# A change to a kernel

A Trainium2 kernel in raw Bass. Each change is traced through the code before it is run; then its result is given, and at the end why.

## The inputs

From the reference program:

~~~python
D_MODEL = 1024
BATCH = 1
SEQ = 512
DEPTH = 1
GDN_HEADS = 8
GDN_DK = 128
GDN_DV = 128
GDN_CONV = 4
GDN_CHUNK = 64
DSA_HEADS = 8
DSA_KV_HEADS = 2
DSA_DH = 128
IDX_HEADS = 8
IDX_DIM = 64
TOPK_MAX = 256
Q_BLOCK = 128
D_FF = 2816
FFN_CONV = 3
EPS = 1e-6
GDN_QK_W = GDN_HEADS * GDN_DK
GDN_V_W = GDN_HEADS * GDN_DV
GDN_CONV_CH = 2 * GDN_QK_W + GDN_V_W
DSA_Q_W = DSA_HEADS * DSA_DH
DSA_KV_W = DSA_KV_HEADS * DSA_DH
IDX_Q_W = IDX_HEADS * IDX_DIM
IN_SPLITS = (GDN_CONV_CH, GDN_V_W, GDN_HEADS, GDN_HEADS,
             DSA_Q_W, DSA_KV_W, DSA_KV_W, IDX_Q_W, IDX_DIM, IDX_HEADS,
             D_MODEL, D_MODEL)
N_IN = GDN_CONV_CH + GDN_V_W + 2 * GDN_HEADS + DSA_Q_W + 2 * DSA_KV_W + IDX_Q_W + IDX_DIM + IDX_HEADS + 2 * D_MODEL
DEPTH_2 = 2
N_A = DEPTH_2 // 2
N_B = DEPTH_2 - N_A
RMS_EPS = 1e-6
FOX_HEADS = 16
FOX_HEAD_DIM = D_MODEL // FOX_HEADS
FOX_WIDTH = FOX_HEADS * FOX_HEAD_DIM
MLA_HEADS = 16
MLA_NOPE = 64
MLA_ROPE = 32
MLA_V = 64
def setup_inputs(seed=0):
    out = dict(first_inputs(seed))
    for name, value in second_inputs(seed + 1).items():
        if name != "x":
            out[name + "_2"] = value
    return out
def setup_inputs(seed=0):
    import zlib
    import numpy as np
    out = dict(_drawn_inputs(seed))
    spreads = {}
    factors = {'gdn_norm_g': 6.115,
     'idx_k_norm_g': 5.148,
     'branch_gate_b': 8.0,
     'norm2_g': 3.099,
     'ffn_conv_b': 2.92,
     'attn_norm_2': 4.992,
     'ffn_norm_2': 2.843,
     'kv_norm_2': 8.0,
     'ckv_norm_2': 8.0,
     'cq_norm_2': 8.0,
     'final_norm_2': 2.79}
    for name, (base, spread) in spreads.items():
        noise = np.random.default_rng([zlib.crc32(name.encode()), seed]).standard_normal(out[name].shape)
        drawn = base * np.exp(spread * noise) if base else spread * noise
        out[name] = __import__('jax').numpy.asarray(drawn.astype(out[name].dtype))
    for name, factor in factors.items():
        out[name] = (out[name] * factor).astype(out[name].dtype)
    return out
~~~

## The kernel

This version passes the check below. Parts that the changes do not touch are left out, as marked.

~~~python
from contextlib import ExitStack
import numpy as np
import concourse.bass as bass
from concourse import mybir
F32 = mybir.dt.float32
F32R = mybir.dt.float32r
BF16 = mybir.dt.bfloat16
I32 = mybir.dt.int32
ACT = mybir.ActivationFunctionType
ALU = mybir.AluOpType
AX = mybir.AxisListType.X
P = 128
# ... lines 13 to 15 left out
DT = D // P
# ... lines 17 to 19 left out
GH = 8
# ... lines 21 to 29 left out
SEGS = [("misc", 1, 8), ("gk", 8, 8), ("gq", 8, 8), ("gv", 8, 8), ("zga", 16, 8),
# ... lines 31 to 36 left out
BASE, KT, CNT = {}, {}, {}
_n = 0
for _name, _c, _k in SEGS:
    BASE[_name], CNT[_name], KT[_name] = _n, _c, _k
    _n += _c
PANELS = _n
KT_OF = [k for _, c, k in SEGS for _ in range(c)]
# ... lines 44 to 65 left out
XR, YR, YH, SQ, NROW, NTMP, NHI = {}, {}, {}, {}, {}, {}, {}
# ... lines 67 to 70 left out
    NROW[_name], NTMP[_name], NHI[_name] = _row, _tmp, _hi
# ... lines 72 to 86 left out
def build(nc, I, out):
    with ExitStack() as ctx:
# ... lines 89 to 93 left out
        xh, xl = sb("xh", [P, DT, T], F32R), sb("xl", [P, DT, T], F32R)
        yh = sb("yh", [P, DT, T], F32R)
        yh_at = nc.sbuf_base - 4 * DT * T
        yl = sb("yl", [P, DT, T], F32R)
# ... lines 98 to 106 left out
        rrow = sb("rrow", [P, T])
# ... lines 108 to 116 left out
        pb = [ctx.enter_context(nc.psum_tensor(f"bank{i}", [P, T], F32)) for i in range(8)]
# ... lines 118 to 152 left out
        n_ms, n_ev, n_pw, n_dg, n_row = (sem("norm_" + n) for n in ("sums", "mean", "rsqrt", "diag", "row"))
        n_tmp, n_hi = sem("norm_scaled"), sem("norm_hi")
        f_ready, gate_mul = sem("qkv_silu"), sem("gate_multiplied")
        gate_silu, prod_done, yh_done = sem("gate_silu"), sem("products_gated"), sem("y_hi")
        s_out = sem("stored")
        block = ctx.enter_context(nc.Block())
        def wait(eng, s, v, base=0):
            if isinstance(v, int) and v <= 0:
                return
            eng.wait_ge(s, v + base if base else v)
# ... lines 163 to 170 left out
        def load(sp, seg, after=None):
# ... lines 172 to 179 left out
        def split_hi(act, n, half, par, kt):
            act.wait_ge(w_raw[par], (half + 1) * 16)
            cols = slice(0, kt * P)
            if n in PARTED:
                act.wait_ge(p_mm, PARTED.index(n) + 1)
                act.activation(wh[:, par, 0:CUT * P], raw[:, par, 0:CUT * P], ACT.Copy).then_inc(p_hi, 1)
                cols = slice(CUT * P, kt * P)
            wait(act, mm_done, n - 1)
            act.activation(wh[:, par, cols], raw[:, par, cols], ACT.Copy).then_inc(w_hi, 1)
        def split_lo(dve, n, half, par, kt):
            dve.wait_ge(w_hi, n + 1)
            cols = slice(CUT * P if n in PARTED else 0, kt * P)
            dve.tensor_tensor(wl[:, par, cols], raw[:, par, cols], wh[:, par, cols].bitcast(F32),
                              ALU.subtract).then_inc(w_lo, 1)
# ... lines 194 to 267 left out
        def slice_k(pe, n, par, k, kt, hi, lo, tile0, free=None):
            weights_ready(pe, n, k)
            if k == 0:
                wait(pe, out_free, n - 1 if free is None else free)
            w, x, bank = B(k), tile0 + k, pb[par]
            pe.matmul(bank[:, :], wh[:, par, w], hi[:, x, :], start=(k == 0), stop=False)
            pe.matmul(bank[:, :], wh[:, par, w], lo[:, x, :], start=False, stop=False)
            last = pe.matmul(bank[:, :], wl[:, par, w], hi[:, x, :], start=False, stop=(k == kt - 1))
            if k == kt - 1:
                last.then_inc(mm_done, 1)
            elif k == CUT - 1 and n + 2 in PARTED:
                last.then_inc(p_mm, 1)
# ... lines 280 to 286 left out
        def sum_squares(pool, name, cnt):
            for t in range(cnt):
                m = SQ[name] + t
                pool.wait_ge(sq_done, m + 1)
                if t == 0:
                    wait(pool, n_ms, NROW[name])
# ... lines 293 to 296 left out
        def row_of(pe, bank):
            for b in range(NB):
                m = pe.matmul(bank[:, B(b)], rowT[:, b:b + 1].broadcast_to([P, P]), ident, start=True, stop=True)
            return m
# ... lines 301 to 309 left out
        def norm_pe_row(pe, name):
            if name == "final1":
                pe.wait_ge(n_dg, 1)
                pe.matmul(pb[6][:, :], ones, diag[:, :], start=True, stop=True).then_inc(n_row, 1)
                return
            pe.wait_ge(n_pw, NROW[name] + 1)
            row_of(pe, pb[6]).then_inc(n_row, 1)
        def norm_dve(dve, name, src, dim, gain, between=None):
            cnt, dst, own = NORMS[name]
            if own:
# ... lines 320 to 324 left out
                dve.wait_ge(n_row, n)
# ... lines 326 to 335 left out
        def norm_act(act, name):
# ... lines 337 to 339 left out
            for t in range(cnt):
                act.wait_ge(n_tmp, NTMP[name] + t + 1)
                act.activation(hi[:, t0 + t, :], tmpb[:, t % 2, :], ACT.Copy).then_inc(n_hi, 1)
# ... lines 343 to 345 left out
        def late_hi(act, name, t, src, gain=None):
            hi, _, _, _, t0 = late_place(name)
            act.activation(tile_of(hi, t + t0 if t0 else t), src, ACT.Copy, scale=V(gain or name, t)).then_inc(n_hi, 1)
        def late_lo(dve, name, t, src, gain=None):
# ... lines 350 to 354 left out
            dve.scalar_tensor_tensor(out=tile_of(lo, tt), in0=src, scalar=V(gain or name, t),
                                     in1=tile_of(hi, tt).bitcast(F32), op0=ALU.mult, op1=ALU.subtract).then_inc(rdy, 1)
        def late_pe(pe, name):
            return {(0, 4): lambda: norm_pe(pe, name, row=False), (0, 7): lambda: norm_pe_row(pe, name)}
        def late_pool(pool, name):
            pool.wait_ge(n_ev, NROW[name] + 1)
# ... lines 361 to 365 left out
        def late_row(dve, name, dst):
            dve.wait_ge(n_row, NROW[name] + 1)
# ... lines 368 to 406 left out
        def copy_out(eng, dst, off=0):
            def post(n, t, q, r, bank):
# ... lines 409 to 411 left out
                eng.activation(tile_of(dst, t + off if off else t), bank[:, :], ACT.Copy).then_inc(out_free, 1)
# ... lines 413 to 431 left out
        def hidden_dve(dve, l, ch, norm=None):
            first, _ = PAIRS[ch]
            side = {0: 0, 1: FT}
            def post(n, t, q, r, bank):
# ... lines 436 to 444 left out
                dve.tensor_tensor(scaled, bank[:, :], rrow[:, :], ALU.mult).then_inc(out_free, 1)
# ... lines 446 to 457 left out
        def hidden_act(act, l, ch):
            first, cnt = PAIRS[ch]
            def product_hi(q):
                act.wait_ge(prod_done, q + (HIDDEN_BEFORE[l] + first + 1))
                act.activation(tile_of(yh, q), pr, ACT.Copy).then_inc(yh_done, 1)
# ... lines 463 to 476 left out
        def hidden_pool(pool, l, ch):
            first, cnt = PAIRS[ch]
            def body(q):
                pool.wait_ge(yh_done, q + (YH[l] + first + 1))
                pool.tensor_tensor(tile_of(yl, q), pr, tile_of(yh, q).bitcast(F32), ALU.subtract).then_inc(y_ready, 1)
# ... lines 482 to 513 left out
        ALONE = 5
        ZGA = BASE["zga"]
        PAIR0 = [ZGA + ALONE, ZGA + ALONE + 2, ZGA + ALONE + 5, ZGA + ALONE + 8]
# ... lines 517 to 633 left out
        def conv_act(act):
            for m in range(ZGA + ALONE):
                split_hi(act, m + 2, (m + 2) // 2, m % 2, 8)
                if m == 0:
                    act.wait_ge(mm_done, 1)
                    act.activation(misc, pb[0][:, :], ACT.Copy).then_inc(out_free, 1)
# ... lines 640 to 686 left out
                if m in (11, 19):
                    act.wait_ge(g_cr, 1 + (m == 19))
                    act.activation(rowsR[0:8, 2 * (m == 19), :], pb[6][0:8, :], ACT.Copy).then_inc(g_rh, 1)
# ... lines 690 to 701 left out
        def gate_act(act, n):
            t, second = gate_tile(n)
            act.wait_ge(mm_done, n + 1)
            if second:
                wait(act, g_gm, t - 1)
                act.activation(gtmp[t % 2], pb[n % 2][:, :], ACT.Sigmoid, bias=V("gba", t)).then_inc(out_free, 1)
            else:
                act.wait_ge(g_qk, t + 1)
                act.activation(kF[:, t, :], pb[n % 2][:, :], ACT.Silu).then_inc(out_free, 1)
# ... lines 711 to 715 left out
        def conv_dve(dve):
            for m in range(ZGA + ALONE):
# ... lines 718 to 749 left out
                three = lambda ap: ap.rearrange("p (a b) -> p a b", b=GH)
# ... lines 751 to 817 left out
        def gdn_masks(pool, i, lv):
            for s in range(2):
                wait(pool, g_y, 4 * (i - 1) + 2 * lv + s + 1)
                pool.tensor_tensor(blk(bm_[lv][s]), blk(aA[:, 2 * i + s, :]), rep(M(f"lev{LV[lv]}"), NB), ALU.mult).then_inc(g_bm, 1)
# ... lines 822 to 847 left out
        def gdn_pe(pe):
            pe.wait_ge(g_att, GH)
            pe.wait_ge(g_cons, 24)
            for i in range(GITER):
                for lv, l in enumerate(LV):
# ... lines 853 to 864 left out
                    for s in range(2):
# ... lines 866 to 870 left out
                        mm4(pe, b[2], bm_[lv][s], t0_[s]).then_inc(g_y, 1)
                    pair_fill(pe, i, 3 * lv + 1)
                    for s in range(2):
                        hd, b, n = 2 * i + s, gbanks(s), 4 * i + 2 * lv + s + 1
                        pe.wait_ge(g_ys, n)
                        if lv == 0:
# ... lines 877 to 881 left out
                    pair_fill(pe, i, 3 * lv + 2)
# ... lines 883 to 909 left out
        def gdn_act(act):
            def gate(n):
                split_hi(act, n + 2, n // 2 + 1, n % 2, 8)
                gate_act(act, n)
            for i in range(GITER):
                three = pair_panels(i) == 3
                for lv in range(2):
# ... lines 917 to 929 stand in the diff
                    act.activation(uu[s], b[2][:, :], ACT.Copy).then_inc(g_uws, 1)
                    act.wait_ge(g_uw, hd * 2 + 2)
                    wait(act, g_ot, 2 * i)
                    act.activation(ww[s], b[0][:, :], ACT.Copy, scale=-1.0).then_inc(g_uws, 1)
                gate(PAIR0[i] + three)
# ... lines 935 to 938 left out
                gate(PAIR0[i] + 1 + three)
# ... lines 940 to 946 left out
        def gdn_dve(dve):
            def gate(n):
                split_lo(dve, n + 2, n // 2 + 1, n % 2, 8)
                gate_dve(dve, n)
            for i in range(GITER):
                three = pair_panels(i) == 3
                if i > 0:
                    gdn_out(dve, i - 1)
                for lv, l in enumerate(LV):
                    for s in range(2):
                        hd, b = 2 * i + s, gbanks(s)
                        dve.wait_ge(g_z, 4 * i + 2 * lv + s + 1)
                        odd = half_of(tT[hd % 4], l, 1)
                        dve.tensor_tensor(odd, odd, packed(b[1][:, 0:256], l), ALU.subtract).then_inc(g_tu, 1)
                    if lv == 0 and three:
                        gate(PAIR0[i])
# ... lines 963 to 1011 left out
        d_vt, d_vr, d_vh, d_vl, d_s, d_m, d_e, d_n, d_pt, d_th, d_tl, d_o, d_y = (
            sem("att_" + n) for n in "v_turned v_raw v_hi v_lo logits maxima exps normalised turned turned_hi "
# ... lines 1014 to 1058 left out
        def index_act(act):
            for p in range(17):
# ... lines 1061 to 1064 left out
                if p == 3:
                    act.wait_ge(i_key, 2)
                    act.wait_ge(i_z, 2)
                    for half in range(2):
                        rows = slice(64 * half, 64 * half + 64)
                        act.activation(ikh[rows, half, :], ikn[rows, :], ACT.Copy).then_inc(i_kh, 1)
# ... lines 1071 to 1078 left out
                if 1 <= p < 5:
                    act.activation(iqh[:, p - 1, :], pb[n % 2][:, :], ACT.Copy).then_inc(i_qh, 1)
                else:
                    if p in (0, 5):
                        act.wait_ge(out_free, n)
                    act.activation(projected(p), pb[n % 2][:, :], ACT.Copy).then_inc(out_free, 1)
                if p == 12:
                    for g in range(2):
                        act.wait_ge(d_vt, g + 1)
                        act.activation(vraw[g], pb[5 + g][:, :], ACT.Copy).then_inc(d_vr, 1)
                        act.activation(vD[:, 0, :, B(g)], blk(pb[5 + g][:, :]), ACT.Copy).then_inc(d_vh, 1)
        def index_pool(pool):
# ... lines 1091 to 1094 left out
            pool.wait_ge(n_ev, NROW["ikn"] + 1)
# ... lines 1096 to 1112 left out
        def index_dve(dve):
            for p in range(7):
                n = IDX + p
                if p == 1:
                    dve.wait_ge(i_mean, 1)
                    dve.tensor_tensor(xc, DS[:, 16, :], pb[4][:, :], ALU.subtract).then_inc(i_key, 1)
# ... lines 1119 to 1247 left out
        def dsa_act(act):
            for h_ in range(-1, 9):
                p, c = dsa_p[(h_ + 1) % 2], (h_ + 1) % 2
                def exps(j):
                    act.wait_ge(d_m, 3 * h_ + 4 + j)
                    for i in GROUPS[j]:
                        at, col_ = p[:, POFF[i]:POFF[i] + (i + 1) * P], slice(COL[i], COL[i] + 1)
                        m = act.activation(at, at, ACT.Exp, bias=dm[:, c, col_], scale=-1.0, accum_out=ds_[:, c, col_])
                    m.then_inc(d_e, 1)
                def turned(t):
                    bank, c0, w = TURNED[t]
                    act.wait_ge(d_pt, 3 * h_ + t + 1)
                    act.activation(pTd[:, 0, c0:c0 + w], bank, ACT.Copy).then_inc(d_th, 1)
# ... lines 1261 to 1271 left out
                if h_ >= 1:
                    act.wait_ge(gate_mul, h_)
                    act.activation(yh[:, h_ - 1, :], sgb[h_ - 1], ACT.Copy).then_inc(yh_done, 1)
# ... lines 1275 to 1321 left out
        def dsa_pool(pool):
            for h_ in range(0, 10):
# ... lines 1324 to 1327 left out
                if h_ >= 2:
                    t = h_ - 2
                    pool.wait_ge(yh_done, t + 1)
                    pool.tensor_tensor(yl[:, t, :], sgb[t], yh[:, t, :].bitcast(F32), ALU.subtract).then_inc(y_ready, 1)
# ... lines 1332 to 1337 left out
        h_qk, h_ql, h_kb = (sem("fox_" + n) for n in "qk_hi q_lo kb".split())
# ... lines 1339 to 1349 left out
        def decay_dve(dve, step):
            if step == 0:
                dve.wait_ge(out_free, BASE["ff"] + 1)
# ... lines 1353 to 1358 left out
            if step == 2:
# ... lines 1360 to 1367 left out
                dve.scalar_tensor_tensor(out=dec_lo[R16, :], in0=frow[R16, :], scalar=-8.0, in1=dec_hi[R16, :].bitcast(F32),
                                         op0=ALU.mult, op1=ALU.subtract).then_inc(f_1, 1)
# ... lines 1370 to 1385 left out
        h_s, h_m, h_e, h_n, h_t, h_th, h_tl, h_o, h_y = d_s, d_m, d_e, d_n, d_pt, d_th, d_tl, d_o, d_y
        h_hot, h_b, h_f = (sem("heads_" + n) for n in "one_hot lower_half y_lo".split())
# ... lines 1388 to 1392 left out
        class Heads:
# ... lines 1394 to 1404 left out
            def panel(self, h_):
                if self.name == "mla" and h_ == 0:
                    return BASE["uqa"]
                if h_ >= 16:
                    return BASE[self.nxt] + h_ - 16
                return BASE["uqb"] + h_ - 1 if self.name == "mla" else BASE["fqk"] + h_
# ... lines 1411 to 1414 left out
        FOX = Heads("fox", 8, 0.125, None, None, vF_, fox_p,
# ... lines 1416 to 1425 left out
        def heads_pe(pe, A):
            def panel_slices(some):
                for hp, k in some:
# ... lines 1429 to 1431 left out
                    else:
                        pe.wait_ge(h_f, A.first // 2 + k - 3)
                        slice_k(pe, n, n % 2, k, 8, yh, yl, 0)
            def dots(h_):
                g = A.first + h_
                pe.wait_ge(out_free, (BASE["uv1"] if A.name == "mla" and h_ == 0 else A.panel(h_)) + 1)
                if A.name == "fox":
# ... lines 1439 to 1441 left out
                    pe.wait_ge(h_kb, 3 * h_ + 3)
# ... lines 1443 to 1452 left out
            def turn(h_, t):
                g, p = A.first + h_, A.p[h_ % 2]
                if t == 0:
                    pe.wait_ge(h_n, g + 1)
# ... lines 1457 to 1494 left out
        def project_act(act, h_):
            c = h_ % 3
            act.wait_ge(out_free, FOX.panel(h_) + 1)
            if h_ >= 3:
                act.wait_ge(h_s, 3 * (FOX.first + h_) - 6)
            act.activation(QA[LO, c, :], qk[LO, :], ACT.Copy).then_inc(h_qk, 1)
            act.activation(KA[HI64, c, :], qk[HI64, :], ACT.Copy).then_inc(h_qk, 1)
        def project_dve(dve, h_):
            dve.wait_ge(h_qk, 2 * h_ + 1)
            dve.tensor_tensor(QA[HI64, h_ % 3, :], qk[LO, :], QA[LO, h_ % 3, :].bitcast(F32), ALU.subtract).then_inc(h_ql, 1)
        def project_pool(pool, h_):
            c = h_ % 3
            pool.drain()
            pool.wait_ge(h_qk, 2 * h_ + 2)
            pool.tensor_tensor(KB_[c][LO, :], qk[HI64, :], KA[HI64, c, :].bitcast(F32), ALU.subtract).then_inc(h_kb, 1)
            pool.drain()
            pool.tensor_copy(KA[LO, c, :], KA[HI64, c, :]).then_inc(h_kb, 1)
            pool.drain()
            pool.tensor_copy(QB[LO, c, :], QA[LO, c, :]).then_inc(h_kb, 1)
            pool.drain()
        def heads_act(act, A):
            for h_ in range(-1, 17):
                g = A.first + h_
                p, c = A.p[(h_ + 1) % 2], (h_ + 1) % 2
                def exps(j):
                    act.wait_ge(h_m, 3 * (g + 1) + j + 1)
                    for i in GROUPS[j]:
                        at, col = p[:, POFF[i]:POFF[i] + (i + 1) * P], slice(COL[i], COL[i] + 1)
                        m = act.activation(at, at, ACT.Exp, bias=hm[:, c, col], scale=-1.0, accum_out=hs[:, c, col])
                    m.then_inc(h_e, 1)
                def turned(t):
# ... lines 1526 to 1545 stand in the diff
                    turned(1)
                if h_ + 1 < 16:
# ... lines 1548 to 1556 stand in the diff
                    act.wait_ge(h_y, g)
                    act.activation(yh[:, h_ // 2 - 1, :], A.y[(h_ // 2 - 1) % 2], ACT.Copy).then_inc(yh_done, 1)
        def project(dve, A, h_):
            n = A.panel(h_)
            bank = pb[n % 2]
            dve.wait_ge(mm_done, n + 1)
            if A.name == "mla":
                if h_ >= 3:
                    dve.wait_ge(h_s, 3 * (A.first + h_) - 6)
# ... lines 1566 to 1572 stand in the diff
            for h_ in range(-1, 17):
                g, c = A.first + h_, (h_ + 1) % 2
                p = A.p[c]
                def low(t):
                    bank, w = ((5, 512), (6, 512), (5, 256))[t]
                    dve.wait_ge(h_th, 3 * g + t + 1)
                    dve.tensor_tensor(A.lo[t][:, 0:w], pb[bank][:, 0:w], A.hi[t][:, 0:w].bitcast(F32), ALU.subtract)\
                        .then_inc(h_tl, 1)
                def halves():
                    p_, s = (h_ - 1) // 2, (h_ - 1) % 2
                    dve.wait_ge(h_b, g - 8)
                    if s == 0 and p_ >= 2:
                        dve.wait_ge(h_f, A.first // 2 + p_ - 5)
                    dve.tensor_tensor(A.y[p_ % 2][HALF[s], :], pb[7][HALF[0], :], A.tmp[HALF[0], :], ALU.add).then_inc(h_y, 1)
                def scaled():
# ... lines 1588 to 1593 left out
                    m.then_inc(h_n, 1)
                if A.name == "mla" and h_ + 2 < 16:
                    project(dve, A, h_ + 2)
                for j, group in enumerate(GROUPS):
# ... lines 1598 to 1602 left out
                            m = dve.tensor_tensor_reduce(p[:, POFF[i]:POFF[i] + (i + 1) * P], spot(i), causal[:, (3 - i) * P:T],
                                                         -A.scale, -FILL, ALU.add, ALU.min, hm[:, c, COL[i]:COL[i] + 1])
                        m.then_inc(h_m, 1)
                    if j == (2 if A.name == "fox" else 0) and h_ >= 1:
# ... lines 1607 to 1621 stand in the diff
            if h_ >= 3:
                pool.wait_ge(h_s, 3 * (FOX.first + h_) - 6)
            pool.drain()
            pool.tensor_copy(QB[HI64, h_ % 3, :], mats[HI64, MO["hot"], h_:h_ + 1].broadcast_to([64, T])).then_inc(h_hot, 1)
            pool.drain()
        def fox_zeros(pool):
            pool.wait_ge(n_ms, NROW["final1"] + 2)
# ... lines 1629 to 1632 left out
        def heads_pool(pool, A):
            if A.name == "fox":
                for h_ in range(3):
                    one_hot(pool, h_)
# ... lines 1637 to 1652 stand in the diff
            pe.wait_ge(w_lo, n + 1)
            par = n % 2
            order = [(k, b) for k in range(2) for b in range(NB)] if first and not last else \
                [(k, b) for b in range(NB) for k in range(2)]
            for k, b in order:
# ... lines 1658 to 1662 left out
                pe.matmul(pb[banks[b]][:, :], xh[:, x + k, B(b)], wh[:, par, w], start=first and k == 0, stop=False)
                pe.matmul(pb[banks[b]][:, :], xh[:, x + k, B(b)], wl[:, par, w], start=False, stop=False)
                m = pe.matmul(pb[banks[b]][:, :], xl[:, x + k, B(b)], wh[:, par, w], start=False, stop=last and k == 1)
# ... lines 1666 to 1672 left out
        def v_hi_act(act, A, n, half, banks, col=None):
            if A.name == "fox":
                act.wait_ge(n_dg, 1)
            for b in range(NB):
# ... lines 1677 to 1680 left out
                act.activation(v_tile(A, b, half, 0), by_head(pb[banks[b]][:, :]), ACT.Copy,
                               scale=1.0 if col is None else col[:, b:b + 1]).then_inc(v_hi, 1)
        def v_lo_dve(dve, A, n, half, banks, col=None):
            for b in range(NB):
                dve.wait_ge(v_hi, VH_BEFORE[A.name] + 4 * half + b + 1)
                hi, lo, src = v_tile(A, b, half, 0).bitcast(F32), v_tile(A, b, half, 1), by_head(pb[banks[b]][:, :])
                if col is None:
                    m = dve.tensor_tensor(lo, src, hi, ALU.subtract)
                else:
                    m = dve.scalar_tensor_tensor(out=lo, in0=src, scalar=col[:, b:b + 1], in1=hi, op0=ALU.mult,
                                                 op1=ALU.subtract)
                m.then_inc(out_free if A.name == "fox" or b == NB - 1 else v_lo, 1)
        V_BEFORE, VH_BEFORE = {"fox": 0, "mla": 6}, {"fox": 0, "mla": 8}
# ... lines 1694 to 1725 left out
        def _(sp):
# ... lines 1727 to 1732 left out
            for t in (0, 1, 2, 3, 6, 4, 5, 7):
                if t < 6:
                    sp.wait_ge(n_tmp, NTMP["final2"] + t + 1)
                else:
                    sp.wait_ge(n_pw, NROW["final2"] + 1 + t - 5)
# ... lines 1738 to 1740 left out
        def _(pool):
# ... lines 1742 to 1756 left out
            for t in range(8):
                m = SQ["c2dn"] + 2 * t
                for k, total in ((0, ssq[:, :]), (1, ssq2)):
                    pool.wait_ge(sq_done, m + k + 1)
                    if t == 0:
                        wait(pool, n_ms, NROW["final1"])
# ... lines 1763 to 1766 left out
            for k, name in enumerate(("final1", "an0")):
                pool.wait_ge(n_ev, NROW[name] + 1)
# ... lines 1769 to 1782 left out
            pool.wait_ge(n_pw, NROW["cqn"] + 1)
# ... lines 1784 to 1794 left out
            pool.wait_ge(n_dg, 3)
            for t in (6, 7):
                pool.wait_ge(n_hi, NHI["final2"] + t + 1)
                pool.tensor_tensor(h[:, t, :], gained[:, t, :], rrow[:, :], ALU.mult).then_inc(n_pw, 1)
        @block.scalar
        def _(act):
# ... lines 1801 to 1807 left out
            act.activation(identb[:, :], ident, ACT.Copy).then_inc(s_maskb, 1)
            act.activation(maskTb[:, :], M("maskT"), ACT.Copy).then_inc(s_maskb, 1)
            act.activation(selR[0:8, :, :], ident[0:8, 0:8].unsqueeze(2).broadcast_to([8, GH, P]), ACT.Copy).then_inc(g_sel, 1)
# ... lines 1811 to 1833 left out
            split_hi(act, BASE["fqk"] + 2, BASE["fqk"] // 2 + 1, BASE["fqk"] % 2, 8)
            act.wait_ge(f_3, 1)
            project_act(act, 0)
            heads_act(act, FOX)
            split_and(act, split_hi, "fo", square_h(act, "fo", "fn0"))
            act.dma_start(posi, I["pos"].broadcast_to([P, T])).then_inc(s_pos, 16)
            for ch in range(3):
                hidden_act(act, "s", ch)
                split_and(act, split_hi, f"s{ch}dn", square_h(act, "s2dn", "kvn") if ch == 2 else None)
# ... lines 1843 to 1845 left out
            def kva_post(n, t, q, r, bank):
                if t < 2:
                    act.wait_ge(mm_done, BASE["kva"])
                    for k in range(4 * t, 4 * t + 4):
                        late_hi(act, "an1", k, h[:, k, :])
            split_and(act, split_hi, "kva", kva_post)
            act.wait_ge(out_free, BASE["kva"] + 3)
            act.wait_ge(mm_done, BASE["kva"] + 3)
# ... lines 1854 to 1856 left out
            act.activation(kM[HI64, 0, :], pb[2][HI64, :], ACT.Copy).then_inc(r_k0, 1)
            def dq_post(n, t, q, r, bank):
                if t == 4:
                    for k in range(2):
                        act.wait_ge(c_n, k + 1)
                        act.activation(xh[:, k, :], ckr[:, k, :], ACT.Copy).then_inc(c_hi, 1)
# ... lines 1863 to 1865 left out
            split_and(act, split_hi, "dq", dq_post)
            def uk_post(n, t, q, r, bank):
                for o in range(NB):
                    k_tile_wait(act, n, t, o)
                    act.activation(kM[LO, 8 * t + 2 * o, :], pb[KB[t][o]][LO, :], ACT.Copy).then_inc(k_ea, 1)
            split_and(act, split_hi, "uk", uk_post)
            split_and(act, split_hi, "uv0", lambda n, t, q, r, bank: v_hi_act(act, MLA, n, 0, VB0))
            split_and(act, split_hi, "uqa", None)
            split_and(act, split_hi, "uv1", lambda n, t, q, r, bank: v_hi_act(act, MLA, n, 1, VB0))
            heads_act(act, MLA)
            split_and(act, split_hi, "mo", square_h(act, "mo", "fn1"))
            def m2dn_act(n, t, q, r, bank):
                act.wait_ge(out_free, n + 1)
                square(act, "m2dn", t, r, h[:, t, :])
                act.activation(gained[:, t, :], h[:, t, :], ACT.Copy, scale=V("final2", t)).then_inc(n_hi, 1)
# ... lines 1881 to 1888 stand in the diff
                dve.wait_ge(first_sq, t + 1)
                if t == 0:
                    dve.tensor_copy(ssq[:, :], kF[:, 0, :]).then_inc(first_sum, 1)
                else:
# ... lines 1893 to 1896 left out
            split_lo(dve, 0, 0, 0, KT_OF[0])
            late_row(dve, "norm1", rrow[:, :])
            for t in range(DT + 1):
                if t < DT:
                    if t >= 2:
                        dve.wait_ge(x_ready, t - 1)
                    dve.scalar_tensor_tensor(out=tmpb[:, t % 2, :], in0=h[:, t, :], scalar=V("norm1", t), in1=rrow[:, :],
                                             op0=ALU.mult, op1=ALU.mult).then_inc(n_tmp, 1)
                if t >= 1:
                    dve.wait_ge(n_hi, t)
                    dve.tensor_tensor(xl[:, t - 1, :], tmpb[:, (t - 1) % 2, :], xh[:, t - 1, :].bitcast(F32),
                                      ALU.subtract).then_inc(x_ready, 1)
            split_lo(dve, 1, 0, 1, KT_OF[1])
# ... lines 1910 to 1922 left out
            dve.wait_ge(n_ms, NROW["final1"] + 2)
            dve.tensor_scalar(ra_, pb[7][:, 0:NB], 1.0 / D, EPS, ALU.mult, ALU.add).then_inc(n_ev, 1)
            dve.wait_ge(n_pw, NROW["final1"] + 1)
# ... lines 1926 to 1930 left out
            dve.wait_ge(n_pw, NROW["an0"] + 1)
            dve.tensor_tensor(rb2, ra_, rb2, ALU.mult)
            dve.drain()
            dve.tensor_tensor(blk(diag[:, :]), rep(ident, NB), bc(rb2, P), ALU.mult).then_inc(n_dg, 1)
# ... lines 1935 to 1937 left out
            def fv0_post(n, t, q, r, bank):
                if t == 0:
                    late_row(dve, "final1", rrow[:, :])
                    dve.tensor_tensor(blk(diag[:, :]), rep(ident, NB), bc(ra_, P), ALU.mult).then_inc(n_dg, 1)
                if t == 2:
                    dve.wait_ge(n_row, NROW["final1"] + 2)
                if t >= 2:
                    final_h(t - 2)
                if t == 3:
                    v_lo_dve(dve, FOX, n, 0, VB, rb2)
            split_and(dve, split_lo, "fv0", fv0_post)
            def ff_post(n, t, q, r, bank):
                dve.wait_ge(mm_done, n + 1)
                dve.tensor_tensor(frow, bank[:, :], rrow[:, :], ALU.mult).then_inc(out_free, 1)
            split_and(dve, split_lo, "ff", ff_post)
            decay_dve(dve, 0)
            def fv1_post(n, t, q, r, bank):
                if t < 2:
                    decay_dve(dve, t + 1)
                final_h(t + 2)
                if t < 2:
                    final_h(6 + t)
# ... lines 1960 to 1967 stand in the diff
            split_and(dve, split_lo, "fo", add_to_h(dve, "fn0"), True)
            late_mean(dve, "fn0", D)
            for ch in range(3):
                hidden_dve(dve, "s", ch, "fn0" if ch == 0 else None)
# ... lines 1972 to 1975 left out
            def kva_post(n, t, q, r, bank):
                if t == 0:
                    late_row(dve, "kvn", rrow[:, :])
                    dve.wait_ge(r_cs, 1)
                    dve.tensor_tensor(rt, cs, rrow[:, :], ALU.mult)
                    dve.wait_ge(out_free, n)
                dve.wait_ge(mm_done, n + 1)
                if t < 2:
                    dve.tensor_tensor(ckr[:, t, :], bank[:, :], rrow[:, :], ALU.mult).then_inc(out_free, 1)
# ... lines 1985 to 1991 left out
            def dq_post(n, t, q, r, bank):
# ... lines 1993 to 2000 left out
                if t == 4:
                    for k in range(2):
                        dve.wait_ge(c_hi, k + 1)
                        dve.tensor_tensor(xl[:, k, :], ckr[:, k, :], xh[:, k, :].bitcast(F32), ALU.subtract)\
# ... lines 2005 to 2019 left out
            dve.wait_ge(n_row, NROW["cqn"] + 1)
# ... lines 2021 to 2023 left out
            split_and(dve, split_lo, "uqa", lambda n, t, q, r, bank: project(dve, MLA, 0))
# ... lines 2025 to 2031 left out
            dve.wait_ge(n_ms, NROW["final2"] + 1)
            dve.tensor_scalar(rowT[:, :], pb[7][:, 0:NB], 1.0 / D, EPS, ALU.mult, ALU.add)
            dve.drain()
            dve.wait_ge(n_ms, NROW["final2"] + 2)
            dve.scalar_tensor_tensor(out=rowT[:, :], in0=pb[4][:, 0:NB], scalar=1.0 / D, in1=rowT[:, :],
                                     op0=ALU.mult, op1=ALU.add).then_inc(n_ev, 1)
            dve.wait_ge(n_row, NROW["final2"] + 1)
            for t in range(6):
                dve.wait_ge(n_hi, NHI["final2"] + t + 1)
                dve.tensor_tensor(h[:, t, :], gained[:, t, :], pb[6][:, :], ALU.mult).then_inc(n_tmp, 1)
        @block.tensor
        def _(pe):
            pe.wait_ge(s_const, 32)
            pe.wait_ge(first_sum, DT)
            for b in range(NB):
# ... lines 2047 to 2052 left out
            for t in range(GBF):
                for k in range(8):
                    slice_k(pe, GB + t, (GB + t) % 2, k, 8, xh, xl, 0)
            dsa_pe(pe)
            products(pe, "wout", yh, yl, first=2)
            for ch in range(3):
                products(pe, f"c{ch}up", xh, xl, ready=(x_ready, XR["norm2"]), between=late_pe(pe, "norm2") if ch == 0 else None)
# ... lines 2060 to 2066 left out
            def row_r1():
                pe.wait_ge(n_dg, 2)
                pe.matmul(pb[7][:, :], ones, diag[:, :], start=True, stop=True).then_inc(n_row, 1)
            for t in range(4):
                token_products(pe, BASE["fv0"] + t, 2 * t, t == 0, t == 3, VB, None, (x_ready, XR["an0"] + 2 * t))
# ... lines 2072 to 2077 left out
            for k in range(8):
                slice_k(pe, BASE["ff"], BASE["ff"] % 2, k, 8, xh, xl, 0, BASE["fv0"])
            for t in range(4):
                token_products(pe, BASE["fv1"] + t, 2 * t, t == 0, t == 3, VB,
                               lambda b: pe.wait_ge(out_free, BASE["fv0"] + b + 1))
# ... lines 2083 to 2089 stand in the diff
                products(pe, f"s{ch}up", xh, xl, ready=(x_ready, XR["fn0"]), between=late_pe(pe, "fn0") if ch == 0 else None)
                products_down(pe, f"s{ch}dn", lambda k: (y_ready, YR["s"] + PAIRS[ch][0] + k + 1))
            products(pe, "kva", xh, xl, ready=(x_ready, XR["kvn"]), between=late_pe(pe, "kvn"))
            def k_rope():
                pe.wait_ge(out_free, BASE["kva"] + 3)
                pe.matmul(pb[2][:, :], M("ropesel"), rt, start=True, stop=True).then_inc(r_kr, 1)
            products(pe, "dq", yh, yl, ready=(y_ready, YR["an1"]),
# ... lines 2097 to 2100 left out
            for t in range(2):
                n = BASE["uk"] + t
                pe.wait_ge(w_lo, n + 1)
                for o in range(NB):
                    if t == 1 and o < 2:
                        pe.wait_ge(out_free, BASE["uk"])
# ... lines 2107 to 2110 left out
                    for k in range(2):
                        w = B(2 * o + k)
                        pe.matmul(bank, wh[:, n % 2, w], xh[:, k, :], start=(k == 0), stop=False)
                        pe.matmul(bank, wh[:, n % 2, w], xl[:, k, :], start=False, stop=False)
                        m = pe.matmul(bank, wl[:, n % 2, w], xh[:, k, :], start=False, stop=(k == 1))
# ... lines 2116 to 2120 left out
            def freed_by_k(b):
                if b % 2 == 0:
                    pe.wait_ge(k_ev, 3 + 3 * (b // 2))
                else:
                    pe.wait_ge(out_free, BASE["uk"] + 1 + b // 2)
                pe.wait_ge(k_ea, (3, 4, 7, 8)[b])
            def freed_by_v(b):
                if b < NB - 1:
                    pe.wait_ge(v_lo, b + 1)
                else:
                    pe.wait_ge(out_free, BASE["uv0"] + 1)
            token_products(pe, BASE["uv0"], 0, True, True, VB0, freed_by_k)
            for k in range(6):
                pe.wait_ge(x_ready, XR["cqn"] + k + 1)
                slice_k(pe, BASE["uqa"], BASE["uqa"] % 2, k, 6, xh, xl, 2)
            token_products(pe, BASE["uv1"], 0, True, True, VB0, freed_by_v)
            for k in range(6):
                slice_k(pe, BASE["uqb"], BASE["uqb"] % 2, k, 6, xh, xl, 2)
            pe.wait_ge(r_kall, 15)
            heads_pe(pe, MLA)
            products(pe, "mo", yh, yl, first=2)
            for ch in range(3):
                products(pe, f"m{ch}up", xh, xl, ready=(x_ready, XR["fn1"]), between=late_pe(pe, "fn1") if ch == 0 else None)
# ... lines 2144 to 2146 left out
                m = pe.matmul(pb[7][:, b:b + 1], ssq[:, B(b)], ones[:, 0:1], start=True, stop=True)
            m.then_inc(n_ms, 1)
            pe.wait_ge(sq_done, SQ["m2dn"] + 8)
            for b in range(NB):
# ... lines 2151 to 2158 stand in the diff
def _rows(w):
    k = w.shape[0] // (2 * P)
    return np.ascontiguousarray(w.reshape(k, 2, P, T).transpose(0, 2, 1, 3)).reshape(k, P, 2 * T)
def _columns(v):
# ... lines 2163 to 2200 left out
        for ch, (first, cnt) in enumerate(PAIRS):
# ... lines 2202 to 2204 left out
    r.update(fqk=f[:, 0:2048].reshape(D, 2, 16, 64).transpose(0, 2, 1, 3).reshape(D, 2048), ff=_spread([(0, f[:, 3072:])]),
             fo=a["fox_w_o_2"][0])
# ... lines 2207 to 2259 left out
~~~

## The check

Each version is built for the chip and then run in the instruction-level simulator with its race detector on. The run must end, and the outputs must be finite and agree with the reference within bounds. A version can fail by a data race, a semaphore race, a deadlock, NaN or inf, wrong values, a read of memory that it has not written, or a refusal by the build. The simulator fills memory that was never written with NaN and refuses most reads of bytes that still belong to an earlier tile. The race detector takes semaphore waits and drains, with what follows from them, as order. Queue order serves between TensorE's matmuls and transposes, except in the row-tile case below; on another engine it does not order a compute instruction's write after an earlier compute instruction's read, whatever the distance. It also counts as data races, when nothing orders them, two engines on one PSUM bank and 32-partition quadrant, reads included; two matmuls from different row tiles of one tiling mode into one bank and quadrant; and two Pool instructions in which different Q7 cores both read or both write the same 16 partitions, the cores being counted from each operand's start partition. A wait on an engine's compute instruction covers its earlier compute instructions. Most reads of SBUF or PSUM bytes last written under another tensor's name are refused, padding included.

## Change 1, to the kernel above

~~~diff
--- before.py
+++ after.py
@@ -917,13 +917,16 @@
                     for s in range(2):
                         act.wait_ge(g_t0, 4 * i + 2 * lv + s + 1)
                         act.activation(t0_[s], gbanks(s)[0][:, :], ACT.Copy).then_inc(g_t0s, 1)
+                    if lv == 1 and three:
+                        n = PAIR0[i]
+                        split_hi(act, n + 2, n // 2 + 1, n % 2, 8)
                     for s in range(2):
                         act.wait_ge(g_y, 4 * i + 2 * lv + s + 1)
                         if lv == 0:
                             wait(act, g_oss, 2 * i)
                         act.activation(yy[s], gbanks(s)[2][:, :], ACT.Copy).then_inc(g_ys, 1)
-                    if lv == 0 and three:
-                        gate(PAIR0[i])
+                    if lv == 1 and three:
+                        gate_act(act, PAIR0[i])
                 for s in range(2):
                     hd, b = 2 * i + s, gbanks(s)
                     act.wait_ge(g_uw, hd * 2 + 1)
@@ -1526,20 +1529,26 @@
                     bank, w = ((5, 512), (6, 512), (5, 256))[t]
                     act.wait_ge(h_t, 3 * g + t + 1)
                     act.activation(A.hi[t][:, 0:w], pb[bank][:, 0:w], ACT.Copy).then_inc(h_th, 1)
+                def next_panel():
+                    if h_ + 4 < 18:
+                        n = A.panel(h_ + 4)
+                        split_hi(act, n, n // 2, n % 2, KT_OF[n])
+                fox = A.name == "fox"
+                early = fox and h_ < 13
+                if fox and h_ >= 0:
+                    next_panel()
                 if h_ >= 1:
                     act.wait_ge(h_o, g)
                     wait(act, h_y, g - 1)
                     act.activation(A.tmp[HALF[0], :], pb[7][HALF[1], :], ACT.Copy).then_inc(h_b, 1)
-                early = A.name == "fox" and h_ + 2 < 16
-                if early:
+                if fox and h_ + 2 < 16:
                     project_act(act, h_ + 2)
+                if not fox or h_ < 0:
+                    next_panel()
+                if h_ + 1 < 16:
                     exps(0)
-                    exps(1)
-                elif h_ + 1 < 16:
-                    if h_ + 4 < 18:
-                        n = A.panel(h_ + 4)
-                        split_hi(act, n, n // 2, n % 2, KT_OF[n])
-                    exps(0)
+                    if early:
+                        exps(1)
                 if 0 <= h_ < 16:
                     wait(act, h_o, g)
                     turned(0)
@@ -1548,9 +1557,6 @@
                     if not early:
                         exps(1)
                     exps(2)
-                if early and h_ + 4 < 18:
-                    n = A.panel(h_ + 4)
-                    split_hi(act, n, n // 2, n % 2, KT_OF[n])
                 if 0 <= h_ < 16:
                     turned(2)
                 if h_ >= 2 and h_ % 2 == 0:
@@ -1566,7 +1572,8 @@
                 dve.tensor_tensor(A.q[h_ % 3], bank[:, :], cs, ALU.mult).then_inc(out_free, 1)
             else:
                 wait(dve, h_qk, 2 * h_)
-                wait(dve, h_kb, 3 * h_)
+                if h_ >= 1:
+                    dve.wait_ge(h_kb, 3 * h_ - 2)
                 wait(dve, h_ql, h_)
                 dve.tensor_tensor(qk, bank[:, :], rrow[:, :], ALU.mult).then_inc(out_free, 1)
         def heads_dve(dve, A):
@@ -1607,15 +1614,20 @@
                         halves()
                 if A.name == "fox" and h_ + 2 < 16:
                     project_dve(dve, h_ + 2)
+                low_first = A.name == "mla" or h_ >= 13
                 if 0 <= h_ < 16:
                     low(0)
                     low(1)
-                    if A.name == "mla" or h_ >= 13:
+                    if low_first:
                         low(2)
                 if h_ + 1 < 16:
                     scaled()
-                if 0 <= h_ < 13 and A.name == "fox":
+                if 0 <= h_ < 16 and not low_first:
                     low(2)
+                if h_ == 16:
+                    dve.wait_ge(h_f, A.first // 2 + 3)
+                    dve.wait_ge(yh_done, YH[{"fox": "foxo", "mla": "mlao"}[A.name]] + 8)
+                    dve.tensor_tensor(yl[:, 7, :], A.y[1], yh[:, 7, :].bitcast(F32), ALU.subtract).then_inc(h_f, 1)
                 if A.name == "fox" and h_ + 3 < 16:
                     project(dve, A, h_ + 3)
         def one_hot(pool, h_):
@@ -1637,16 +1649,21 @@
                 decay_pool(pool)
                 project_pool(pool, 0)
             for h_ in range(-1, 17):
-                if A.name == "fox" and h_ + 2 < 16:
+                if A.name == "fox" and h_ < 0:
                     project_pool(pool, h_ + 2)
                 if h_ + 4 < 18:
                     n = A.panel(h_ + 4)
                     pool.wait_ge(w_lo, n)
                     split_lo(pool, n, n // 2, n % 2, KT_OF[n])
+                if A.name == "fox" and 0 <= h_ and h_ + 2 < 16:
+                    project_pool(pool, h_ + 2)
                 if A.name == "fox" and 0 <= h_ and h_ + 3 < 16:
                     one_hot(pool, h_ + 3)
-                if h_ >= 2 and h_ % 2 == 0:
-                    t = h_ // 2 - 1
+                lag = 0 if A.name == "fox" else 1
+                if h_ - lag in range(2, 15, 2):
+                    t = (h_ - lag) // 2 - 1
+                    if t == 6:
+                        pool.wait_ge(h_n, A.first + 16)
                     pool.wait_ge(yh_done, YH[{"fox": "foxo", "mla": "mlao"}[A.name]] + t + 1)
                     pool.tensor_tensor(yl[:, t, :], A.y[t % 2], yh[:, t, :].bitcast(F32), ALU.subtract).then_inc(h_f, 1)
         def token_products(pe, n, x, first, last, banks, freed=None, ready=None):
@@ -1881,8 +1898,8 @@
             for ch in range(3):
                 hidden_act(act, "m", ch)
                 split_and(act, split_hi, f"m{ch}dn", m2dn_act if ch == 2 else None)
-            act.wait_ge(n_row, NROW["final2"] + 2)
-            act.activation(rrow[:, :], pb[5][:, :], ACT.Copy).then_inc(n_dg, 1)
+            act.wait_ge(n_row, NROW["final2"] + 1)
+            act.activation(rrow[:, :], pb[6][:, :], ACT.Copy).then_inc(n_dg, 1)
         @block.vector
         def _(dve):
             for t in range(DT):
@@ -1960,8 +1977,8 @@
                 if t == 3:
                     v_lo_dve(dve, FOX, n, 1, VB, rb2)
             split_and(dve, split_lo, "fv1", fv1_post)
+            project(dve, FOX, 0)
             split_lo(dve, BASE["fqk"] + 2, BASE["fqk"] // 2 + 1, BASE["fqk"] % 2, 8)
-            project(dve, FOX, 0)
             project_dve(dve, 0)
             project(dve, FOX, 1)
             heads_dve(dve, FOX)
@@ -2083,7 +2100,7 @@
             for t in range(2):
                 n = BASE["fqk"] + t
                 for k in range(8):
-                    slice_k(pe, n, n % 2, k, 8, xh, xl, 0, BASE["ff"] + 1 + 4 * t)
+                    slice_k(pe, n, n % 2, k, 8, xh, xl, 0, BASE["ff"] + 1)
             heads_pe(pe, FOX)
             products(pe, "fo", yh, yl, first=2)
             for ch in range(3):
@@ -2151,8 +2168,7 @@
                 m = pe.matmul(pb[4][:, b:b + 1], sqb[:, 1, B(b)], ones[:, 0:1], start=True, stop=True)
             m.then_inc(n_ms, 1)
             pe.wait_ge(n_pw, NROW["final2"] + 1)
-            for bank in (6, 5):
-                row_of(pe, pb[bank]).then_inc(n_row, 1)
+            row_of(pe, pb[6]).then_inc(n_row, 1)
 def _panels(w):
     k, n = w.shape
     return np.ascontiguousarray(w.reshape(k // P, P, n // P, P).transpose(2, 1, 0, 3)).reshape(n // P, P, -1)
~~~

### Trace

1. The diff, hunk by hunk.
   - `gdn_act`: `gate(PAIR0[i])` at lv 0 becomes a `split_hi` before the `yy` copies at lv 1 and `gate_act` after them (`wh`, `w_hi`, `out_free`).
   - `heads_act`: `next_panel()` moves earlier for fox; `early` becomes `h_ < 13`.
   - `project`: the `h_kb` wait goes from `3*h_` to `3*h_ - 2` (buffer `qk`).
   - `heads_dve`: `low_first` is named; a new DVE subtract writes `yl[:, 7, :]` at h_ = 16.
   - `heads_pool`: `split_lo` goes before `project_pool` for h_ >= 0; the `yl` work covers t = 0..6, lags by one for mla, and waits `h_n` at t = 6.
   - ACT tail: `rrow` is copied from `pb[6]` at `n_row` +1 instead of `pb[5]` at +2.
   - DVE: `project(dve, FOX, 0)` goes before `split_lo`.
   - PE: the fqk slices wait `BASE["ff"] + 1` for both t.
   - PE tail: `row_of` is issued only for `pb[6]`.

2. gdn gate. DVE still runs `gate(PAIR0[i])` at lv 0, after both `g_tu` increments. With n = PAIR0[i], its `split_lo` waits `w_hi >= n+3`, which ACT now gives at lv 1, after `g_t0` 4i+3 and 4i+4. Can this close a cycle? DVE has already posted both lv 0 `g_tu` increments. The `split_hi` needs `mm_done >= n+1`, that is panel n finished. ACT `gate_act(n)` needs the lv 1 `g_y`, whose product uses `bm_` and `t0_`. The Pool mask waits `g_y` of lower counts. The next DVE step waits `g_z`, which comes after `g_ys`, and ACT posts that before `gate_act`. No printed line of this chain needs DVE beyond lv 0. The slices that `pair_fill` assigns to each point are left out, so the rest of the interlock cannot be checked; the printed lines show no cycle.

3. `project` and `qk`. Head h overwrites `qk`, whose readers for head h-1 are the two ACT copies (`h_qk` up to 2h), the DVE subtract (`h_ql` up to h) and Pool's first subtract. Pool's increments for head h-1 are numbers 3(h-1)+1 to 3h. The first, 3h-2, is the only one whose instruction reads `qk`; the other two read `KA` and `QA`. For h = 1 the wait is 1, for h = 15 it is 43. The new wait covers exactly the read of `qk`. Closed.

4. Fox panel order. At h_ = 0 ACT splits panel fqk+4 after `mm_done >= fqk+3`, that is panel fqk+2, before `project_act(2)`. That projection itself waits `out_free` of panel fqk+2, so the split asks for nothing later than the projection did. Pool then runs `split_lo` before `project_pool(2)`, in ACT's order. At h_ = -1 ACT projects 1 and then splits fqk+3; Pool does the same. At h_ = 13, `project_act(15)` comes first, then `exps(0)`, `turned(0)`, `turned(1)`, `exps(1)`, `exps(2)`, `turned(2)`. On DVE the maxima precede `low(0..2)`, and `low_first` holds for h_ = 13 as before. No cycle appears in the printed lines.

5. `yl` tile 7. Fox has first = 8. Pool posts `h_f` for t = 0..6, giving 7, and DVE waits 8//2+3 = 7 and then posts 8. PE waits `A.first // 2 + k - 3` = k+1. For mla the same formula starts from the 8 already posted. Is DVE's read of `A.y[1]` ordered after its own `halves` writes? It waits `yh_done` +8; that ACT copy follows `act.wait_ge(h_y, g)` at h_ = 16, which covers both halves. The same chain makes `yh[:, 7, :]` complete. Closed.

6. Pool's t = 6 wait. For fox it occurs at h_ = 14 and asks `h_n >= first + 16`. DVE's `scaled()` runs for h_ = -1..14 and gives 16 increments, the last at h_ = 14. DVE's `halves` of pair 7, at h_ = 15, asks `h_f` 4+7-5 = 6, already given by t = 0..5. In mla, t = 6 comes at h_ = 15, and pair 7 needs t = 5, done at h_ = 13. No circular wait.

7. fqk slices and DVE order. `slice_k` for t = 1 uses the other parity. The order is fv0 (4), ff, fv1 (4), fqk if segments are consecutive, so fqk+1 shares ff's parity bank, whose DVE read posts `out_free` BASE["ff"]+1. The values of `VB` are left out. The old t = 0 wait also stopped at ff+1, so no new requirement shows for its bank. `project(dve, FOX, 0)` before the split needs only panel fqk+0, whose weights are split earlier.

8. Tail of the kernel. Now PE runs one `row_of(pe, pb[6]).then_inc(n_row, 1)`, giving NROW+1. ACT waits exactly that, so the count does not hang. It then executes `act.activation(rrow[:, :], pb[6][:, :], ACT.Copy)`, a read of bank 6 on all 128 partitions. DVE has `dve.wait_ge(n_row, NROW["final2"] + 1)` and six `dve.tensor_tensor(h[:, t, :], gained[:, t, :], pb[6][:, :], ALU.mult)`, which read the same bank and all four quadrants.

9. Is ACT's read ordered with DVE's six? DVE's only other wait in the loop is `n_hi` up to NHI+6, posted by ACT's gained copies before the `rrow` copy. That orders DVE after earlier ACT work, not relative to the copy. DVE never waits `n_dg`, and ACT never waits `n_tmp` here. Pool waits `n_dg` 3, but nothing returns from Pool to DVE. Once `n_row` is posted both engines are released together. The last `n_hi` of ACT precedes its copy, so DVE's loop can run at the same time as the copy.

10. Does read against read matter? The Trainium skill's PSUM page states that ScalarE and VectorE touching one bank and quadrant at once is a collision, reads against reads included, and that only different banks or quadrants are safe. The check counts it too. The old form gave ACT its own bank 5 and DVE bank 6, which kept the reads apart.

11. Ranking. Step 9 is an unordered pair on any schedule, with every relevant line printed. The gdn interlock of step 2 is only unresolved. The run should be rejected for two engines reading PSUM bank 6 with no order between them: ACT's `rrow` copy and DVE's final multiplications.

Verdict before the run: it fails with a data race (chance of passing: 4 in 100).

### Result

The version failed with a data race.

~~~text
PsumBankConflict: PSUM bank conflict (core 0): DVE READ(bank6) and the earlier Activation READ(bank6) both use PSUM bank 6, partitions 0-31, and nothing orders them: the earlier instruction is Activation instruction #1378 and engine DVE is only synchronized with Activation instructions through #1376.
Prior Instruction I-4834 : ACT Activation wait:S[norm_row]>=11 out=[dt.float32@b_rrow_set:[[512, 128], [1, 512]]] in=[dt.float32@bank6_set:[[512, 128], [1, 512]], 0, 1, 0] func=ActivationFunctionType.Copy  update:S[norm_diag]++1
Current Instruction I-8869 : DVE TensorTensor wait:S[norm_hi]>=63 out=[dt.float32@b_h_set:[[4096, 128], [1, 512]]] in=[dt.float32@b_arena_set+4096:[[21888, 128], [1, 512]], dt.float32@bank6_set:[[512, 128], [1, 512]]] op=AluOpType.mult  update:S[norm_scaled]++1
~~~

## Trying a fix

Step 9 found it: Activation #1378, waiting `norm_row` >= 11, is the `rrow` copy; the DVE multiply waiting `norm_hi` >= 63 is covered only through #1376. DVE must wait for that copy's `n_dg` increment, which keeps the single `row_of`.

~~~diff
--- before.py
+++ after.py
@@ -2054,4 +2054,5 @@
                                      op0=ALU.mult, op1=ALU.add).then_inc(n_ev, 1)
             dve.wait_ge(n_row, NROW["final2"] + 1)
+            dve.wait_ge(n_dg, 3)
             for t in range(6):
                 dve.wait_ge(n_hi, NHI["final2"] + t + 1)
~~~

The printed `n_dg` increments are two on DVE and the third on ACT's `rrow` copy, the count that Pool already awaits. A wait for 3 puts all six reads of bank 6 behind that copy. No cycle arises: the copy needs only PE's `n_row`, whose DVE input `n_ev` is posted earlier. The failure lay at the kernel's tail, so a hidden earlier fault is unlikely; the remaining risks are a late race and the output comparison. Chance of passing: 93 in 100.

The patched version passed the check.

The run confirms the order that step 9 found missing, in the simulator; the patched version was not run on a chip. The patch cures the fault: all six DVE reads now follow ACT's copy, and the single `row_of` stays. DVE's six multiplications may no longer run beside that copy. DVE could instead read `rrow` after the same wait. The change's other hunks passed only together, so none is proven alone.

## Why change 1 failed

By the check's rule, two engines on one PSUM bank and 32-partition quadrant need an order between them, reads included. Before the change separate banks protected these lines: ACT copied from bank 5 while DVE read bank 6. The Trainium skill's PSUM page measures ScalarE-read with VectorE-read on one bank and quadrant as an error with mostly wrong data, so a chip whose reads overlap is harmed (this kernel on a chip: not run).

The trace in hindsight. The verdict was right. Step 9 decided it, with steps 8 and 10. One detail of step 4 is false: at h_ = 13 `project_act(15)` does not come first on ACT, because `next_panel()` (the split of panel h_ + 4 = 17) and the `A.tmp` copy precede it; the verdict did not rest on that. Step 4's "asks for nothing later than the projection did" holds for `mm_done` only: `split_hi` also waits on `w_raw` for the new panel's weights, which the projection does not, and the load lines are left out. Step 2 rested on the left-out slices of `pair_fill`, and step 7 on the left-out `VB` and segment list ("if segments are consecutive"). The patched version leaves those edits in place and passes, which settles both doubts for the simulator.

To carry over. When a change points an instruction at another PSUM bank, check whether another engine accesses that bank and quadrant with no order between the two, because any two engines on one bank and quadrant need an order, even if both only read.
